# A change to a kernel

A Trainium2 kernel in raw Bass. Each change is traced through the code before it is run; then its result is given, and at the end why.

## The inputs

From the reference program:

~~~python
D_MODEL = 1024
BATCH = 1
SEQ = 256
DEPTH = 1
GRID_W = 64
CTX_LEN = 256
N_HEADS = 4
D_KEY = D_MODEL // 2
D_VAL = D_MODEL
HEAD_K = D_KEY // N_HEADS
HEAD_V = D_VAL // N_HEADS
DECAY_RANK = 16
DECAY_TAU = 16.0
CHUNK = 64
D_CONV = D_MODEL
CONV_W = 3
D_FF = ((-(-8 * D_MODEL // 3)) + 255) // 256 * 256
EPS = 1e-6
IN_SPLITS = (D_KEY, D_KEY, D_VAL, D_VAL, 2 * DECAY_RANK, D_CONV, D_CONV, D_CONV, D_MODEL, D_MODEL)
N_IN = sum(IN_SPLITS)
Q_BLOCK = 128
D_FF_2 = 2816
FFN_RES_WEIGHT = 0.5
ADA_SUBLAYERS = 3
ADA_WIDTH = ADA_SUBLAYERS * 3 * D_MODEL
MLA_HEADS = 8
MLA_Q_RANK = 256
MLA_KV_RANK = 128
MLA_NOPE = 64
MLA_ROPE = 32
MLA_V = 64
ROPE_THETA = 10000.0
CA_HEADS = 8
CA_HEAD_DIM = 64
CA_LEFT_CHUNKS = 8
CA_BAND = CA_LEFT_CHUNKS + 1
MAX_REL_DIST = 256
CA_WIDTH = CA_HEADS * CA_HEAD_DIM
MLA_OUT_WIDTH = MLA_HEADS * MLA_V
W_IN_COLS = MLA_Q_RANK + MLA_KV_RANK + MLA_ROPE + 3 * CA_WIDTH + 2 * D_MODEL
NEG_INF = -1e30
_drawn_inputs = setup_inputs
def setup_inputs(seed=0):
    out = dict(first_inputs(seed))
    for name, value in second_inputs(seed + 1).items():
        if name != "x":
            out[name + "_2"] = value
    return out
def setup_inputs(seed=0):
    import zlib
    import numpy as np
    out = dict(_drawn_inputs(seed))
    spreads = {}
    factors = {'ctx': 2.909,
     'c_ctx': 4.092,
     'b_ada': 4.261,
     'g_mix': 6.292,
     'w_dec_up': 3.168,
     'b_dec': 38.377,
     'g_head': 64.0,
     'g_ffn': 29.118,
     'g_final': 2.794,
     'mla_q_norm_2': 8.0,
     'mla_kv_norm_2': 3.252,
     'rel_bias_2': 4.617,
     'ffn2_norm_2': 3.999}
    for name, (base, spread) in spreads.items():
        noise = np.random.default_rng([zlib.crc32(name.encode()), seed]).standard_normal(out[name].shape)
        drawn = base * np.exp(spread * noise) if base else spread * noise
        out[name] = __import__('jax').numpy.asarray(drawn.astype(out[name].dtype))
    for name, factor in factors.items():
        out[name] = (out[name] * factor).astype(out[name].dtype)
    return out
~~~

## The kernel

This version passes the check below. Parts that the changes do not touch are left out, as marked.

~~~python
import math
from contextlib import ExitStack
import concourse.bass as bass
from concourse import mybir
F32 = mybir.dt.float32
F32R = mybir.dt.float32r
U32 = mybir.dt.uint32
I32 = mybir.dt.int32
ALU = mybir.AluOpType
ACT = mybir.ActivationFunctionType
AX = mybir.AxisListType
P = 128
D = 1024
T = 256
TT = T // P
KD = D // P
# ... lines 17 to 21 left out
DFF = 2816
NF = DFF // 256
# ... lines 24 to 29 left out
UC = 256
RING = 3
# ... lines 32 to 41 left out
N1, N2, NFF = len(P1), len(P2), 3 * NF
BASE_FFN = [N1, N1 + NFF, N1 + 2 * NFF + N2]
# ... lines 44 to 49 left out
    banks, held, before = [], {}, []
# ... lines 51 to 98 left out
LAST_STEPS = (0, NF - 4, NF - 3, NF - 2)
# ... lines 100 to 109 left out
def build(nc, a, out):
    with ExitStack() as ctx:
# ... lines 112 to 117 left out
        whi = [sb(f"whi{i}", [P, KD * UC], F32R) for i in range(RING)]
        wlo = [sb(f"wlo{i}", [P, KD * UC], F32R) for i in range(RING)]
# ... lines 120 to 122 left out
        B_hi = sb("B_hi", [P, KD, T], F32R)
        B_lo = sb("B_lo", [P, KD, T], F32R)
# ... lines 125 to 128 left out
        bank = [twin[i // 2][:, i % 2, :] for i in range(8)]
        def at(kb, words):
            return arena[:, int(kb * KB):int(kb * KB) + words]
        def at3(kb, *shape):
            n = math.prod(shape)
            v = at(kb, n)
# ... lines 135 to 189 left out
        k_tok = [at3(kb, TT, 2, P) for kb in (48, 50, 44, 46)]
        scT = [at3(68 + 2 * x, TT, 2, P) for x in range(2)]
        later_S = [[at(kb, 512) for kb in kbs] for kbs in ((32, 34, 36), (38, 8, 10))]
# ... lines 193 to 248 left out
        hi_ready = sem("hi_ready")
        lo_ready = sem("lo_ready")
        unit_used = sem("unit_used")
# ... lines 252 to 334 left out
        prod_done = sem("prod_done")
        bank_down = sem("bank_down")
# ... lines 337 to 349 left out
        flo_done = sem("flo_done")
# ... lines 351 to 380 left out
        def ring(u):
            return u % RING
# ... lines 383 to 396 left out
        def feed_forward_steps(eng, f, step):
            end = NF - 1 if f < 2 else NF - 4
            with eng.Fori(0, (end - 1) // 3) as j:
                for m in range(1, 4):
                    step((j, m), m)
            for i in range(end, NF - 1):
                step(i, i)
        def cview(w, c0, n=UC):
            return w.rearrange("(k p) n -> p k n", p=P)[:, :, c0:c0 + n]
        def unit_source(kind, n):
            w1, w2 = a["w_in"][0], a["w_in_2"][0]
            first = {"dd": (w1, DD0), "k": (w1, K0), "v": (w1, V0), "q": (w1, Q0), "g": (w1, G0), "cb": (w1, CB0),
# ... lines 409 to 413 left out
            if kind in first:
                w, c0 = first[kind]
# ... lines 416 to 436 left out
        def _(sp):
            def load_unit(u, kind, n):
                src, k, w = unit_source(kind, n)
                if u >= RING:
                    sp.wait_ge(lo_ready, u - RING + 1)
                dst = dd_w if kind == "dd" else raw[ring(u)][:, 0:k * w].rearrange("p (k w) -> p k w", k=k)
                sp.dma_start(dst, src).then_inc(landed[ring(u)], 16)
# ... lines 444 to 446 left out
            def load_ffn(f):
                w_in, w_out = ffn_w[f]
                u0 = BASE_FFN[f]
                w_in = w_in.rearrange("(k p) n -> p k n", p=P)
                w_out = w_out.rearrange("(k p) n -> p k n", p=P)
                def load(u, i, src, k):
                    sp.wait_ge(lo_ready, lin(3, i, u - RING + 1))
                    sp.dma_start(raw[ring(u)][:].rearrange("p (k w) -> p k w", k=k), src)\
                        .then_inc(landed[ring(u)], 16)
                def piece(a, i, b, n):
                    if isinstance(i, tuple):
                        return bass.ds(lin(a, i, b), n)
                    return slice(a * i + b, a * i + b + n)
                def step(i, m):
                    load(u0 + 2, i, w_in[:, :, piece(UC, i, UC, UC)], KD)
                    load(u0 + 3, i, w_in[:, :, piece(UC, i, DFF + UC, UC)], KD)
                    load(u0 + 4, i, w_out[:, piece(2, i, 0, 2), :], 2)
                    if f < 2:
                        n0 = NADA1 + NADAF * f
                        blk, c0 = ADA[n0 + m]
                        w = (a["w_ada"] if blk == 0 else a["w_ada_2"])[0].rearrange("(p k) n -> p k n", k=KD)
                        if n0 == NADA1 and m == 0:
                            sp.wait_ge(*ada_done(n0 - 1))
                        else:
                            sp.wait_ge(ada_mac, lin(KD, i, KD * ada_order(n0)))
                        sp.dma_start(ada_raw[:], w[:, :, piece(UC, i, c0 - UC * m, UC)]).then_inc(ada_landed, 16)
                    elif m in LAST_STEPS and i == m:
                        load_ada(ADA_LAST + LAST_STEPS.index(m))
                load(u0, 0, w_in[:, :, 0:UC], KD)
                load(u0 + 1, 0, w_in[:, :, DFF:DFF + UC], KD)
                step(0, 0)
                feed_forward_steps(sp, f, step)
                load(u0 + 3 * NF - 1, 0, w_out[:, 2 * (NF - 1):2 * NF, :], 2)
# ... lines 480 to 533 left out
        def norm_dest(n):
            return (B_hi, B_lo) if n == 0 else (A_hi, A_lo)
# ... lines 536 to 555 left out
        def gla_pass(g):
            d, p = divmod(g, 2)
# ... lines 558 to 574 left out
        def _(pool):
# ... lines 576 to 633 left out
            def load_ada(n):
                if n:
                    pool.wait_ge(*ada_done(n - 1))
                else:
                    pool.wait_ge(start_cols, 4)
                    pool.wait_ge(unit_used, 1)
# ... lines 640 to 682 left out
            for h in range(H2):
                pool.wait_ge(lo_ready, BASE_FFN[1] + 6 + 3 * h)
# ... lines 685 to 702 left out
        def _(act):
# ... lines 704 to 710 left out
            def split(u, i=0, count=1):
                if isinstance(i, int) and u + 3 * i >= UNITS:
                    return
                act.wait_ge(landed[ring(u)], landings(u, i))
                if not isinstance(i, int) or u + 3 * i >= RING:
                    act.wait_ge(unit_used, lin(3, i, u - RING + 1))
                run(whi[ring(u)][:], raw[ring(u)][:]).then_inc(hi_ready, count)
            def squares(n):
                for t in range(TT):
                    c = 2 * n + t
                    if n < 2:
                        act.wait_ge(x_in[n], 16)
                        run(wlo[1 + n][:, D * t:D * t + D], (ctxX if n == 0 else X)[:, t, :], ACT.Square,
# ... lines 724 to 734 left out
            def piece_squares(f):
                for t in range(TT):
                    for x in range(2):
                        j, cs = 2 * t + x, slice(512 * x, 512 * x + 512)
                        act.wait_ge(x_piece, 4 * f + j + 1)
                        run(XN[:, t, cs], X[:, t, cs], ACT.Square, scale=float(D) ** -0.5,
                            accum_out=part8[:, j:j + 1]).then_inc(sq_piece, 1)
                        if f == 0:
                            act.wait_ge(xg_piece, j + 1)
                            run(at(32 + 2 * j, 512), xg[:, t, cs], ACT.Square, scale=float(D) ** -0.5,
# ... lines 745 to 763 left out
            def start_quarter(q):
                h, ks = start_h[1][q], slice(2 * q, 2 * q + 2)
# ... lines 766 to 773 left out
                run(B_hi[:, ks, :], h).then_inc(hhi_done, 1)
                act.wait_ge(h_dve, q + 1)
                run(A_hi[:, ks, :], start_h[0][q]).then_inc(hhi_done, 1)
            def conv_high(n):
                act.wait_ge(v_done, n + 1)
                run(B_hi[:, 2 * n:2 * n + 2, :], uS.rearrange("p (m t) -> p m t", m=2)).then_inc(vhi_done, 1)
            def evac1(u):
# ... lines 781 to 783 left out
                act.wait_ge(unit_used, u + 1)
                two = slice(2 * n, 2 * n + 2)
# ... lines 786 to 806 left out
                elif kind in ("ga", "gb"):
                    run((siga if kind == "ga" else sigb)[:, two, :], b3[0], ACT.Sigmoid).then_inc(act_evac, 1)
                    if kind == "ga":
                        act.wait_ge(ont_tr, n + 1)
                        run(B_hi[:, two, :], bank[6 + n % 2][:].rearrange("p (m t) -> p m t", m=2))\
# ... lines 812 to 838 left out
            def decays(g):
# ... lines 840 to 842 left out
                lo, hi = slice(0, T - 1), slice(1, T)
# ... lines 844 to 875 left out
                    evac1(U_V)
                    decays(2)
                    decays(3)
                if u == U_V + 3:
                    for g in range(4):
                        ctx_key_tokens(g)
                if u == U_Q:
                    for g in range(4):
                        key_tokens(g)
            def gla_step(slot):
                if slot in (2, 3, 4):
                    scale_state(0, slot - 2)
                    scale_state(1, slot - 2)
                if slot in (9, 10, 11):
                    scale_state(2, slot - 9)
                    scale_state(3, slot - 9)
            def head_squares():
                act.wait_ge(ox_mm, 4)
                for t in range(TT):
                    for h in range(H1):
                        j = 4 * t + h
                        ins = run(at(52, 2048)[:, HV * j:HV * j + HV],
                                  bank[2 * t + h // 2][:, HV * (h % 2):HV * (h % 2) + HV], ACT.Square,
                                  accum_out=oss[:, j:j + 1])
                    ins.then_inc(osq_done, 1)
            def ffn(f):
                u0, n0 = BASE_FFN[f], NF * f
                def cross_part(i, u, b, o, done):
                    act.wait_ge(unit_used, lin(3, i, u))
                    run(pair3(o), twin[b // 2][:, :, T:2 * T]).then_inc(done, 1)
                def silu(i, u, b):
                    cross_part(i, u, b, aF, first_copy)
                    act.wait_ge(first_sum, lin(1, i, n0 + 1))
                    run(sF, sF, ACT.Silu).then_inc(silu_done, 1)
                    cross_part(i, u + 1, b + 2, bF, second_copy)
                def high(i, m):
                    act.wait_ge(prod_done, lin(1, i, n0 + 1))
                    run(hidden_part(B_hi, m), hF).then_inc(fhi_done, 1)
                def step(i, m):
                    silu(i, u0, 4) if m else silu(0, u0 + 1, 0)
                    split(u0 + 3, i)
                    high(i, m)
                    split(u0 + 4, i)
                    split(u0 + 5, i)
                split(u0 + 2)
# ... lines 921 to 928 stand in the diff
                f2 = "p t r -> p (t r)"
                run(sin.rearrange(f2), ang, ACT.Sin)
                run(cos.rearrange(f2), nrd, ACT.Sin).then_inc(trig_done, 1)
                def evac2(n2):
                    kind, n = P2[n2]
                    b = BANKS2[n2]
                    act.wait_ge(unit_used, BASE_P2 + n2 + 1)
                    two = slice(2 * n, 2 * n + 2)
                    b3 = bank[b[0]][:].rearrange("p (m t) -> p m t", m=2)
                    if kind == "ql":
                        for t in range(TT):
                            run(T0[:, QR * t:QR * t + QR], b3[:, t, :], ACT.Square, accum_out=ss2[:, t:t + 1])
                        run(qlS, b3).then_inc(act_evac, 1)
                    if kind == "kl":
                        for t in range(TT):
                            run(T1[:, KVR * t:KVR * t + KVR], b3[:, t, 0:KVR], ACT.Square,
                                accum_out=ss2[:, TT + t:TT + t + 1])
                        run(klS, b3[:, :, 0:KVR + ROPE]).then_inc(act_evac, 1)
                    if kind in ("cq", "ck"):
                        run((caq if kind == "cq" else cak)[:, two, :], b3).then_inc(act_evac, 1)
                    if kind == "cv":
                        run(cav[:, :, UC * n:UC * n + UC], b3).then_inc(act_evac, 1)
                    if kind == "uq":
                        for t in range(TT):
                            for x in range(2):
                                ins = run(qf[:, t, 4 * x:4 * x + 4, :],
                                          bank[2 * t + x][:, 0:384].rearrange("p (h d) -> p h d", h=4))
                        ins.then_inc(act_evac, 1)
                    if kind == "ukv":
                        for t in range(TT):
                            for x in range(2):
                                src = bank[2 * t + x][:].rearrange("p (h d) -> p h d", h=4)
                                run(kf[:, t, 4 * x:4 * x + 4, 0:NOPE], src[:, :, 0:NOPE])
                                dst = vm[:, t, 4 * x * VD:(4 * x + 4) * VD].rearrange("p (h d) -> p h d", h=4)
                                ins = run(dst, src[:, :, NOPE:NOPE + VD])
                        ins.then_inc(act_evac, 1)
                    if kind in ("ga2", "gb2"):
                        run((siga2 if kind == "ga2" else sigb2)[:, two, :], b3).then_inc(act_evac, 1)
                    if kind == "brb":
                        for x in range(2):
                            act.wait_ge(mg_done, 4 + 2 * n + x + 1)
                            k = 4 * n + 2 * x
                            run(A_hi[:, k:k + 2, :], siga2[:, k:k + 2, :]).then_inc(mghi_done, 1)
                for n2 in range(N2):
                    if P2[n2 - 1] == ("brb", 0):
# ... lines 974 to 978 left out
                    if n2 == 3:
# ... lines 980 to 987 left out
                        run(B_hi[:, 0:3, :], latF).then_inc(lat_hi, 1)
# ... lines 989 to 1023 left out
            def merge_high(kk, m):
# ... lines 1025 to 1028 left out
                run(B_hi[:, k:k + 2, :], b[:].rearrange("p (m t) -> p m t", m=2)).then_inc(ohi_done, 1)
# ... lines 1030 to 1078 left out
        def _(pe):
            def mm(o, l, r, start, stop, **kw):
                return nc.tensor.matmul(o, l, r, start=start, stop=stop, **kw)
            def three(o, w, x, stat_w, first, last, **kw):
                (wh, wl), (xh, xl) = w, x
                for j, (p, q) in enumerate(((wh, xh), (wh, xl), (wl, xh))):
                    l, r = (p, q) if stat_w else (q, p)
                    ins = mm(o, l, r, first and j == 0, last and j == 2, **kw)
                return ins
            def step_product(u, o, x, half, token_major, k, start, w0=None, check=True):
                s = ring(u)
                wh = whi[s][:].rearrange("p (k w) -> p k w", k=KD)
                wl = wlo[s][:].rearrange("p (k w) -> p k w", k=KD)
                ms = slice(P * half, P * half + P)
                if token_major:
                    w, xx = (wh[:, k, :], wl[:, k, :]), (x[0][:, k, ms], x[1][:, k, ms])
                else:
                    ws = ms if w0 is None else slice(w0, w0 + P)
                    w, xx = (wh[:, k, ws], wl[:, k, ws]), (x[0][:, k, :], x[1][:, k, :])
                return three(o, w, xx, not token_major, start, k == KD - 1, skip_group_check=not check)
# ... lines 1099 to 1102 left out
            def first_product(u, o, x, halves, token_major, low, before, w0=None):
                each = 1 if low is hlo_done else 2
                for b in range(KD // each):
                    pe.wait_ge(low, before + b + 1)
# ... lines 1107 to 1111 left out
            A, B = (A_hi, A_lo), (B_hi, B_lo)
# ... lines 1113 to 1135 left out
            def gate(r):
                g0 = GATE_UNITS[r]
                pe.wait_ge(*ada_done(g0 + 3))
                pe.wait_ge(gr_in, 16 * (r + 1))
                for x in range(2):
                    c = UC * ada_pos(g0) + 512 * x
                    ins = mm(bank[gate_bank(r) + x][:], ones[:], acc[:, c:c + 512], True, True)
                ins.then_inc(gr_mm, 1)
# ... lines 1144 to 1158 left out
            def decay_products(g0):
# ... lines 1160 to 1165 left out
                for g in (g0, g0 + 1):
                    d, p, order = gla_pass(g)
                    for h in range(2):
                        for i in range(4):
                            r, c = slice(32 * i, 32 * i + 32), HK * (2 * p + h)
# ... lines 1171 to 1191 left out
            def chunk_state(g, n):
# ... lines 1193 to 1195 left out
                rows = slice(off, off + CH)
# ... lines 1197 to 1222 left out
            def inside_chunks(g):
                d, p, order = gla_pass(g)
                pe.wait_ge(sc_ready, g + 1)
                for t in range(TT):
                    for h in range(2):
                        c = HV * (2 * p + h)
                        mm(bank[2 * t + p][:, HV * h:HV * h + HV], scT[g % 2][:, t, h, :], v_l[:, t, c:c + HV],
                           d == 0 and h == 0, False, skip_group_check=True)
            def between_chunks(g):
# ... lines 1232 to 1234 left out
                for t in range(TT):
                    for h in range(2):
                        for c in (2 * t, 2 * t + 1):
                            S = state(g, order.index(c))
                            off = CH * (c % 2)
                            ins = mm(bank[2 * t + p][off:off + CH, HV * h:HV * h + HV],
                                     q3[:, h, CH * c:CH * c + CH], S[:, HV * h:HV * h + HV], False, True,
                                     skip_group_check=True)
# ... lines 1243 to 1261 left out
                if slot in (2, 3, 4):
                    chunk_state(0, slot - 2)
                    chunk_state(1, slot - 2)
                if slot == 5:
                    scores(0)
                    scores(1)
                if slot == 6:
                    inside_chunks(0)
                    inside_chunks(1)
                if slot in (7, 8):
                    between_chunks(slot - 7)
                if slot in (9, 10, 11):
                    chunk_state(2, slot - 9)
                    chunk_state(3, slot - 9)
                if slot == 12:
                    scores(2)
                    scores(3)
                if slot == 13:
                    inside_chunks(2)
                    inside_chunks(3)
                if slot in (14, 15):
                    between_chunks(slot - 12)
            def ffn(f):
                u0, n0 = BASE_FFN[f], NF * f
                def up_step(u, b, half, k):
                    s = ring(u)
                    ws = slice(P * half, P * half + P)
                    wh = whi[s][:].rearrange("p (k w) -> p k w", k=KD)[:, k, ws]
                    wl = wlo[s][:].rearrange("p (k w) -> p k w", k=KD)[:, k, ws]
                    o = bank[b + half]
                    pair = A_both[:, k, :, :].rearrange("p s t -> p (s t)")
                    if k:
                        mm(o[:, 0:T], wl, A_hi[:, k, :], False, False, skip_group_check=True)
                        return mm(o[:], wh, pair, False, k == KD - 1, skip_group_check=True)
                    mm(o[:], wh, pair, True, False, skip_group_check=True)
                    return mm(o[:, 0:T], wl, A_hi[:, k, :], False, False, skip_group_check=True)
                def up(u, i, b):
                    pe.wait_ge(lo_ready, lin(3, i, u + 1))
                    for half in range(2):
                        for k in range(KD):
                            ins = up_step(u, b, half, k)
                    ins.then_inc(unit_used, 1)
                def first_up(u, b, before):
                    for k in range(KD):
                        pe.wait_ge(hlo_done, before + k + 1)
# ... lines 1307 to 1334 stand in the diff
                up(u0 + 2, 0, 4)
# ... lines 1336 to 1345 stand in the diff
                        kind, t, heads = JOBS[slot]
                        K = P * (t + 1)
                        if slot >= 2:
                            pe.wait_ge(js_sb, slot if slot == NJ - 1 else slot - 1)
                        for x, h in enumerate(heads):
                            if kind == "mla":
                                l, r = qT2[0:QH, h, P * t:P * t + P], kT2[0:QH, h, 0:K]
                            else:
                                rows = slice(64 * (h % 2), 64 * (h % 2) + 64)
                                l, r = caq[rows, h // 2, P * t:P * t + P], cak[rows, h // 2, 0:K]
                            ins = mm(bank[score_bank(slot)][:, K * x:K * x + K], l, r, True, True)
                        ins.then_inc(js_mm, 1)
                    if 2 <= slot < NJ + 2:
                        j = slot - 2
                        pe.wait_ge(jp_done, j + 1)
                        if j:
                            pe.wait_ge(jt_sb, j)
                        for c in range(4):
                            ins = nc.tensor.transpose(bank[7][:, P * c:P * c + P], Pb[j % 2][:, P * c:P * c + P], ident)
                        ins.then_inc(jt_mm, 1)
                    if 3 <= slot < NJ + 3:
                        j = slot - 3
                        kind, t, heads = JOBS[j]
                        pe.wait_ge(jt_sb, j + 1)
                        o = bank[t + 2 * (kind == "ca")]
                        v = vm if kind == "mla" else cav
                        for x, h in enumerate(heads):
                            for kt in range(t + 1):
                                c = P * (x * (t + 1) + kt)
                                ins = mm(o[:, VD * h:VD * h + VD], pT[j % 2][:, c:c + P], v[:, kt, VD * h:VD * h + VD],
                                         kt == 0, kt == t)
                        ins.then_inc(jo_mm, 1)
                def out_group(kk, m):
                    pe.wait_ge(osb_done, kk + 1)
                    b = bank[6] if kk == 0 else bank[m]
                    if kk == 0 and m == 0:
                        pe.wait_ge(js_sb, NJ)
                    if kk == 0 and m == 1:
                        pe.wait_ge(olo_done, 1)
                    o = osb if kk == 0 else osb2
                    for x in range(2):
                        for t in range(TT):
                            f0 = P * (2 * m + x)
                            ins = nc.tensor.transpose(b[:, T * x + P * t:T * x + P * t + P], o[:, t, f0:f0 + P], ident)
                    ins.then_inc(ot_tr, 1)
                for n2, (kind, n) in enumerate(P2):
                    u = BASE_P2 + n2
                    b = BANKS2[n2]
                    s = ring(u)
                    if (kind, n) == ("out2", 0):
                        gate(3)
                    pe.wait_ge(lo_ready, u + 1)
                    wait_banks(n2, BEFORE2[n2][:1] if (kind, n) == ("bra", 0) else BEFORE2[n2], EV2)
                    if kind in ("uq", "ukv"):
                        k0, nk, w = (0, 2, 768) if kind == "uq" else (2, 1, 1024)
                        pe.wait_ge(lat_lo, 1)
                        wh = whi[s][:, 0:nk * w].rearrange("p (k w) -> p k w", k=nk)
                        wl = wlo[s][:, 0:nk * w].rearrange("p (k w) -> p k w", k=nk)
                        for t in range(TT):
                            ts = slice(P * t, P * t + P)
                            for x in range(2):
                                cs = slice(x * w // 2, (x + 1) * w // 2)
                                for k in range(nk):
                                    ins = three(bank[2 * t + x][:, 0:w // 2], (wh[:, k, cs], wl[:, k, cs]),
                                                (B_hi[:, k0 + k, ts], B_lo[:, k0 + k, ts]), False,
                                                k == 0, k == nk - 1)
                        ins.then_inc(unit_used, 1)
                    elif kind in ("bra", "brb"):
# ... lines 1414 to 1416 left out
                        wh = whi[s][:].rearrange("p (k w) -> p k w", k=4)
                        wl = wlo[s][:].rearrange("p (k w) -> p k w", k=4)
                        for m in range(4):
                            if m == 2 and n == 0 and not kk:
                                wait_banks(n2, BEFORE2[n2][1:], EV2)
                            for k in range(4):
                                if m == 0 and n == 0 and k % 2 == 0:
                                    pe.wait_ge(olo_done, 2 * kk + k // 2 + 1)
                                cs = slice(P * m, P * m + P)
                                ins = three(bank[b[m // 2]][:, T * (m % 2):T * (m % 2) + T],
                                            (wh[:, k, cs], wl[:, k, cs]),
                                            (B_hi[:, 4 * kk + k, :], B_lo[:, 4 * kk + k, :]), True,
# ... lines 1429 to 1431 left out
                        ins.then_inc(unit_used, 1)
                    else:
                        first = {"ql": (hlo_done, low_count(4)), "out2": (mglo_done, 4)}
                        if kind in first and n == 0:
                            first_product(u, bank[b[0]], A, 2, True, *first[kind]).then_inc(unit_used, 1)
                            continue
                        for half in range(2):
# ... lines 1439 to 1441 left out
                            if half:
                                ins.then_inc(unit_used, 1)
# ... lines 1444 to 1490 left out
            def start_modulation(q):
# ... lines 1492 to 1495 left out
                for k in range(KD):
                    for i in range(4):
                        x, m = divmod(i, 2)
# ... lines 1499 to 1518 left out
            def decay_quarter(q):
# ... lines 1520 to 1530 left out
                if q == 3:
                    ins.then_inc(unit_used, 1)
            def key_part(q):
                if q == 0:
                    pe.wait_ge(lo_ready, 2)
# ... lines 1536 to 1543 left out
                if q == 3:
                    ins.then_inc(unit_used, 1)
# ... lines 1546 to 1574 left out
            for u, (kind, n) in enumerate(P1):
# ... lines 1576 to 1578 left out
                if kind == "mix_out" and n == 0:
                    gate(0)
                pe.wait_ge(lo_ready, u + 1)
                wait_banks(u, BEFORE1[u], EV1)
                x = B if kind in ("conv_out", "gla_out") else A
                first = {"conv_out": (vlo_done, 0), "gla_out": (onlo_done, 0), "mix_out": (mglo_done, 0)}
                if kind in first and n == 0:
                    first_product(u, bank[b[0]], x, 2, kind in TOKEN_MAJOR, *first[kind]).then_inc(unit_used, 1)
                    continue
                for half in range(2):
# ... lines 1589 to 1593 left out
                    if half:
                        ins.then_inc(unit_used, 1)
# ... lines 1596 to 1617 left out
        def _(dve):
# ... lines 1619 to 1625 left out
            def ts(o, x, s1, s2, op0, op1=ALU.bypass):
# ... lines 1627 to 1633 left out
            def split(u, i=0, count=1):
# ... lines 1635 to 1637 left out
                rest(wlo[ring(u)][:], raw[ring(u)][:], whi[ring(u)][:]).then_inc(lo_ready, count)
            def split_part(u, part):
                dve.wait_ge(hi_ready, u + 1)
                cs = slice(0, 3 * UC) if part == 0 else slice(3 * UC, KD * UC)
                ins = rest(wlo[ring(u)][:, cs], raw[ring(u)][:, cs], whi[ring(u)][:, cs])
                if part:
                    ins.then_inc(lo_ready, 1)
            def adapt(n, i, dst, blk):
# ... lines 1646 to 1648 left out
                for k in range(KD):
# ... lines 1650 to 1652 left out
                    else:
                        ins = ts(dst, ada_raw[:, k, :], c3[:, k, s:s + 1], None, ALU.mult)
                    ins.then_inc(ada_mac, 1)
            def adapt_half(n):
# ... lines 1657 to 1659 left out
                for k in range(4):
# ... lines 1661 to 1664 left out
                    else:
                        ins = ts(dst, ada_half[:, k, :], c, None, ALU.mult)
# ... lines 1667 to 1683 left out
            def norm(n):
                src, dst = (ctxX if n == 0 else xg if n == 3 else X), norm_source(n)
                for t in range(TT):
                    c = 2 * n + t
                    dve.wait_ge(rstd_done, c + 1)
                    ts(dst[:, t, :], src[:, t, :], rstd[:, c:c + 1], None, ALU.mult).then_inc(xn_done, 1)
# ... lines 1690 to 1692 left out
            def start_columns(q):
                k = slice(2 * q, 2 * q + 2)
# ... lines 1695 to 1707 left out
            def start_quarter(q):
                ks = slice(2 * q, 2 * q + 2)
# ... lines 1710 to 1712 left out
                for m in range(2):
                    k = 2 * q + m
                    ins = ts(start_h[0][q][:, m, :], bank[norm_bank(1, q)][:, T * m:T * m + T],
                             scale[:, 0, k:k + 1], shift[:, 0, k:k + 1], ALU.mult, ALU.add)
                ins.then_inc(h_dve, 1)
                for s, (hi, lo) in ((1, (B_hi, B_lo)), (0, (A_hi, A_lo))):
                    dve.wait_ge(hhi_done, 2 * q + (1 if s else 2))
                    rest(lo[:, ks, :], start_h[s][q], hi[:, ks, :]).then_inc(hlo_done, 2)
            def affine(n, k):
                return ts(HF[:, k, :], bank[norm_bank(n, k // 2)][:, k % 2 * T:k % 2 * T + T],
                          scale[:, 0, k:k + 1], shift[:, 0, k:k + 1], ALU.mult, ALU.add)
            def norm_low(n):
# ... lines 1725 to 1728 left out
                def low(k):
                    dve.wait_ge(hhi_done, norm_count(n, k))
                    if k % 4 >= 2:
                        dve.wait_ge(h_dve, h_count(n, k))
                    rest(lo[:, k, :], h[:, k, :], hi[:, k, :]).then_inc(hlo_done, 1)
                dve.wait_ge(as_done, n - 1)
                own(2)
                low(0)
                own(3)
                low(1)
                low(2)
                own(6)
                low(3)
                own(7)
                for k in range(4, KD):
                    low(k)
# ... lines 1745 to 1760 left out
            def conv_low(n):
                dve.wait_ge(vhi_done, n + 1)
                rest(B_lo[:, 2 * n:2 * n + 2, :], uS.rearrange("p (m t) -> p m t", m=2), B_hi[:, 2 * n:2 * n + 2, :])\
                    .then_inc(vlo_done, 1)
            def evac1(u):
                kind, n = P1[u]
                b = BANKS1[u]
                two = slice(2 * n, 2 * n + 2)
                b3 = bank[b[0]][:].rearrange("p (m t) -> p m t", m=2)
                if kind == "ch":
                    dve.wait_ge(unit_used, u + 1)
# ... lines 1772 to 1785 left out
                elif kind == "ga":
                    dve.wait_ge(onhi_done, n + 1)
                    rest(B_lo[:, two, :], bank[6 + n % 2][:].rearrange("p (m t) -> p m t", m=2), B_hi[:, two, :])\
# ... lines 1789 to 1792 left out
                elif kind == "gla_out":
                    T = (T0, T1)[n % 2]
                    T3 = T.rearrange("p (m t) -> p m t", m=2)
                    dve.wait_ge(unit_used, u + 1)
# ... lines 1797 to 1806 left out
            def residual(u, n, b, count, old):
                T = (T0, T1)[n % 2].rearrange("p (t d) -> p t d", t=TT)
                cs = slice(UC * n, UC * n + UC)
                dve.wait_ge(unit_used, u + 1)
                if n >= 2:
                    dve.wait_ge(x_part, n - 1 if old is Xr else n + 2)
                g = GR[:, cs].unsqueeze(1).to_broadcast([P, TT, UC])
# ... lines 1814 to 1817 left out
                tt(X[:, :, cs], old[:, :, cs], T, ALU.add).then_inc(x_part, 1)
            def last_residual(u, b, old):
                n = 3
                T3 = T1.rearrange("p (t d) -> p t d", t=TT)
                cs = slice(UC * n, UC * n + UC)
                dve.wait_ge(x_part, 2 if old is Xr else 5)
                for t in range(TT):
                    if t == 0:
                        dve.wait_ge(half_out, 1 if old is Xr else 2)
                    else:
                        dve.wait_ge(unit_used, u + 1)
                    ins = tt(T3[:, t, :], bank[1 if t else b][:, 0:UC], GR[:, cs], ALU.mult)
# ... lines 1830 to 1834 left out
                    tt(X[:, t, cs], old[:, t, cs], T3[:, t, :], ALU.add).then_inc(x_ready, 1)
            def log_decays(g0):
                for s in range(2):
                    dve.wait_ge(z_abs, 2 * g0 + 2 * s + 2)
                    for g in (g0, g0 + 1):
# ... lines 1840 to 1843 left out
                        for h in range(2):
                            col = VEC["b_dec"] + H1 * d + 2 * p + h
                            ins = ts(token_halves(M[:, h, :]), decay_part(g, s, h), vec[:, col:col + 1], 0.0,
                                     ALU.add, ALU.min)
                        ins.then_inc(z_min, 1)
            def sums(g):
# ... lines 1850 to 1873 left out
                mid, last = middle_and_last(d)
# ... lines 1875 to 1877 left out
                first, at_, of = (0, slice(1, 4), slice(0, 3)) if d == 0 else (3, slice(0, 3), slice(1, 4))
                nc.vector.tensor_copy(alpha[:, g, :, first:first + 1], B4[:, :, first, mid:mid + 1])
                tt(alpha[:, g, :, at_], D4[:, :, of, last], B4[:, :, at_, mid], ALU.add).then_inc(d_done, 1)
            def decayed_keys(g):
                d, p = divmod(g, 2)
# ... lines 1883 to 1885 left out
                lo, edge = (slice(0, T - 1), slice(T - 1, T)) if d == 0 else (slice(1, T), slice(0, 1))
# ... lines 1887 to 1894 left out
            def first_state(g):
# ... lines 1896 to 1898 left out
                for h in range(2):
                    hs = slice(HV * h, HV * h + HV)
                    ins = ts(Eb[g][:, hs], bank[6 + g % 2][:, hs], alpha[:, g, h, c:c + 1], None, ALU.mult)
# ... lines 1902 to 1946 left out
                    add_state(3, slot - 9)
                if slot == 12:
                    mask_scores(2)
                    mask_scores(3)
            def norm_heads():
                dve.wait_ge(gh_in, 16)
                for t in range(TT):
                    dve.wait_ge(orstd_done, t + 1)
                    for h in range(H1):
                        stt(on[:, t, HV * h:HV * h + HV], bank[2 * t + h // 2][:, HV * (h % 2):HV * (h % 2) + HV],
                            orstd[:, 4 * t + h:4 * t + h + 1], ghb, ALU.mult, ALU.mult).then_inc(on_done, 1)
            def ffn(f):
                u0, n0 = BASE_FFN[f], NF * f
                def product(i, b):
                    dve.wait_ge(first_copy, lin(1, i, n0 + 1))
                    if i != 0 or n0:
                        dve.wait_ge(prod_done, lin(1, i, n0))
                    tt(pair3(sF), pair3(aF), twin[b // 2][:, :, 0:T], ALU.add).then_inc(first_sum, 1)
                    dve.wait_ge(second_copy, lin(1, i, n0 + 1))
                    if i != 0 or n0:
                        dve.wait_ge(flo_done, lin(1, i, n0))
                    tt(pair3(hF), pair3(bF), twin[b // 2 + 1][:, :, 0:T], ALU.add).then_inc(second_sum, 1)
                    dve.wait_ge(second_sum, lin(1, i, n0 + 1))
                    dve.wait_ge(silu_done, lin(1, i, n0 + 1))
                    tt(hF, sF, hF, ALU.mult).then_inc(prod_done, 1)
                def low(i, m):
                    dve.wait_ge(fhi_done, lin(1, i, n0 + 1))
                    rest(hidden_part(B_lo, m), hF, hidden_part(B_hi, m)).then_inc(flo_done, 1)
                def step(i, m):
                    product(i, 4 if m else 0)
                    split(u0 + 3, i)
                    low(i, m)
                    split(u0 + 4, i)
                    if f < 2:
                        n1 = NADA1 + NADAF * f
                        if isinstance(i, int):
                            dst = acc[:, UC * (NADAF * f + i):UC * (NADAF * f + i) + UC]
                        else:
                            dst = acc[:, bass.ds(lin(UC, i, UC * NADAF * f), UC)]
                        adapt(n1, i, dst, ADA[n1 + m][0])
                    elif m in LAST_STEPS and i == m:
                        n1 = ADA_LAST + LAST_STEPS.index(m)
                        adapt(n1, 0, acc[:, UC * ada_pos(n1):UC * ada_pos(n1) + UC], ADA[n1][0])
                    split(u0 + 5, i)
                split(u0 + 2)
# ... lines 1992 to 1999 stand in the diff
                if f != 1:
                    dve.wait_ge(fin_in, 16 * (f // 2 + 1))
                for t in range(TT):
                    for x in range(2):
                        j, cs = 2 * t + x, slice(512 * x, 512 * x + 512)
                        if j < 3:
                            dve.wait_ge(bank_down, 3 * f + j + 1)
                        else:
                            dve.wait_ge(unit_used, u0 + 3 * NF)
                        link(stt(yF[j], bank[j][:], 0.5 if f else 1.0, GR[:, cs], ALU.mult, ALU.mult))
                        tt(X[:, t, cs], X[:, t, cs], yF[j], ALU.add).then_inc(x_piece, 1)
                        if f == 0:
                            dve.wait_ge(x_piece, 4 * f + j + 1)
                            tt(yF[j], X[:, t, cs], finrow[0][:, cs], ALU.mult).then_inc(xg_piece, 1)
            def scaled_rows():
                dve.wait_ge(xg_piece, 4)
                for t in range(TT):
                    dve.wait_ge(frs_done, t + 1)
                    ts(X[:, t, :], xg[:, t, :], rstd[:, 12 + t:13 + t], None, ALU.mult).then_inc(x_ready, 1)
            def output_rows():
                dve.wait_ge(x_piece, 12)
                for t in range(TT):
                    tt(xg[:, t, 512:D], X[:, t, 512:D], finrow[1][:, 512:D], ALU.mult).then_inc(xg_piece, 1)
                for t in range(TT):
                    dve.wait_ge(frs_done, 2 + t + 1)
                    dve.wait_ge(sq_piece, 8 + 2 * t + 1)
                    stt(XN[:, t, 0:512], X[:, t, 0:512], rstd[:, 14 + t:15 + t], finrow[1][:, 0:512], ALU.mult,
                        ALU.mult).then_inc(out_done, 1)
            def bias_col(n):
                blk, c0 = ADA[NORM_UNITS[n][0]]
                return (0 if blk == 0 else 48) + c0 // P
            def second():
                dve.wait_ge(pos_in, 16)
                dve.wait_ge(inv_done, 1)
                link(nc.vector.tensor_copy(posf, posi.bitcast(I32)))
                for t in range(TT):
                    ins = ts(ang[:, HR * t:HR * t + HR], inv, posf[:, t:t + 1], None, ALU.mult)
                link(ins)
                magic = 12582912.0
                link(ts(nrd, ang, 1.0 / (2 * math.pi), magic, ALU.mult, ALU.add))
                link(ts(nrd, nrd, magic, None, ALU.subtract))
                for part in TURN:
                    link(stt(ang, nrd, -part, ang, ALU.mult, ALU.add))
                link(ts(ang, ang, 3.1415925, -3.1415925, ALU.min, ALU.max))
                link(stt(nrd, ang, -1.0, ang, ALU.mult, ALU.max))
                ts(nrd, nrd, -1.0, math.pi / 2, ALU.mult, ALU.add).then_inc(ang_done, 1)
                def evac2(n2):
# ... lines 2047 to 2054 left out
                    if kind == "bra":
                        dve.wait_ge(gates_done, 1)
                        dve.wait_ge(unit_used, u + 1)
# ... lines 2058 to 2061 left out
                    if kind == "brb":
                        def merged_low(x):
                            k = slice(4 * n + 2 * x, 4 * n + 2 * x + 2)
# ... lines 2065 to 2067 left out
                        for x in range(2):
                            if x == 0:
                                dve.wait_ge(half_gate, n + 1)
                            else:
                                dve.wait_ge(unit_used, u + 1)
                            k = slice(4 * n + 2 * x, 4 * n + 2 * x + 2)
# ... lines 2074 to 2110 left out
                def job(j):
# ... lines 2112 to 2118 left out
                    if kind == "mla":
                        ins = ts(s3, b3, -(float(QH) ** -0.5), None, ALU.mult)
# ... lines 2121 to 2138 left out
                def merge_low(kk, m):
                    k = slice(4 * kk + 2 * m, 4 * kk + 2 * m + 2)
                    b = bank[6] if kk == 0 else bank[m]
                    dve.wait_ge(ohi_done, 2 * kk + m + 1)
                    rest(B_lo[:, k, :], b[:].rearrange("p (m t) -> p m t", m=2), B_hi[:, k, :]).then_inc(olo_done, 1)
                for n2 in range(N2):
# ... lines 2145 to 2148 left out
                    if n2 == 2:
                        for j, (v, w) in enumerate(((qlS, QR), (klS, KVR))):
                            dve.wait_ge(lat_rs, j + 1)
                            dve.wait_ge(act_evac, EV2[j][1])
                            for t in range(TT):
                                ins = ts(v[:, t, 0:w], v[:, t, 0:w], rs2[:, 2 * j + t:2 * j + t + 1], None, ALU.mult)
                            ins.then_inc(lat_n, 1)
                    if n2 == 3:
                        dve.wait_ge(lat_hi, 1)
                        rest(B_lo[:, 0:3, :], latF, B_hi[:, 0:3, :]).then_inc(lat_lo, 1)
# ... lines 2159 to 2235 left out
def turn_parts():
    left, parts = 2 * math.pi, []
    for _ in range(4):
        e = math.floor(math.log2(left))
        step = 2.0 ** (e - 7)
        p = math.floor(left / step) * step
# ... lines 2242 to 2264 left out
~~~

## The check

Each version is built for the chip and then run in the instruction-level simulator with its race detector on. The run must end, and the outputs must be finite and agree with the reference within bounds. A version can fail by a data race, a semaphore race, a deadlock, NaN or inf, wrong values, a read of memory that it has not written, or a refusal by the build. The simulator fills memory that was never written with NaN and refuses most reads of bytes that still belong to an earlier tile.

## Change 1, to the kernel above

~~~diff
--- before.py
+++ after.py
@@ -921,8 +921,11 @@
                 step(0, 0)
                 feed_forward_steps(act, f, step)
                 silu(NF - 1, u0, 4)
+                if f == 0:
+                    high(NF - 1, NF - 1)
                 split(u0 + 3 * NF)
-                high(NF - 1, NF - 1)
+                if f:
+                    high(NF - 1, NF - 1)
                 split(u0 + 3 * NF + 1)
             def second():
                 act.wait_ge(ang_done, 1)
@@ -1307,28 +1310,46 @@
                         for half in range(2):
                             ins = up_step(u, b, half, k)
                     ins.then_inc(unit_used, 1)
+                def down_bank(u, m, j, first, last):
+                    s = ring(u)
+                    wh = whi[s][:].rearrange("p (k w) -> p k w", k=2)
+                    wl = wlo[s][:].rearrange("p (k w) -> p k w", k=2)
+                    t, x = divmod(j, 2)
+                    ts, cs = slice(P * t, P * t + P), slice(512 * x, 512 * x + 512)
+                    for k in range(2):
+                        kb = 2 * (m % 3) + k
+                        ins = three(bank[j][:], (wh[:, k, cs], wl[:, k, cs]), (B_hi[:, kb, ts], B_lo[:, kb, ts]),
+                                    False, first and k == 0, last and k == 1, skip_group_check=True)
+                    if last and j < 3:
+                        ins.then_inc(bank_down, 1)
+                    return ins
                 def down(u, i, m, first, last):
                     pe.wait_ge(lo_ready, lin(3, i, u + 1))
                     pe.wait_ge(flo_done, lin(1, i, n0 + 1))
-                    s = ring(u)
-                    wh = whi[s][:].rearrange("p (k w) -> p k w", k=2)
-                    wl = wlo[s][:].rearrange("p (k w) -> p k w", k=2)
-                    for t in range(TT):
-                        for x in range(2):
-                            for k in range(2):
-                                ts, cs = slice(P * t, P * t + P), slice(512 * x, 512 * x + 512)
-                                kb = 2 * (m % 3) + k
-                                ins = three(bank[2 * t + x][:], (wh[:, k, cs], wl[:, k, cs]),
-                                            (B_hi[:, kb, ts], B_lo[:, kb, ts]), False,
-                                            first and k == 0, last and k == 1, skip_group_check=True)
-                            if last and 2 * t + x < 3:
-                                ins.then_inc(bank_down, 1)
+                    for j in range(4):
+                        ins = down_bank(u, m, j, first, last)
                     ins.then_inc(unit_used, 1)
+                def last_downs():
+                    ua, ub = u0 + 3 * NF - 4, u0 + 3 * NF - 1
+                    pe.wait_ge(lo_ready, ua + 1)
+                    pe.wait_ge(flo_done, n0 + NF - 1)
+                    for j in range(3):
+                        down_bank(ua, NF - 2, j, False, False)
+                    pe.wait_ge(prod_done, n0 + NF)
+                    gate((1, 2, 4)[f])
+                    pe.wait_ge(lo_ready, ub + 1)
+                    pe.wait_ge(flo_done, n0 + NF)
+                    down_bank(ub, NF - 1, 0, False, True)
+                    down_bank(ub, NF - 1, 1, False, True)
+                    down_bank(ua, NF - 2, 3, False, False).then_inc(unit_used, 1)
+                    down_bank(ub, NF - 1, 2, False, True)
+                    down_bank(ub, NF - 1, 3, False, True).then_inc(unit_used, 1)
                 def step(i, m):
                     pe.wait_ge(prod_done, lin(1, i, n0 + 1))
                     up(u0 + 2, i, 4)
                     up(u0 + 3, i, 6)
-                    down(u0 + 4, i, m, False, False)
+                    if f or i != NF - 2:
+                        down(u0 + 4, i, m, False, False)
                 pe.wait_ge(lo_ready, u0 + 1)
                 first_up(u0, 0, low_count(2 + f + (f == 2)))
                 up(u0 + 1, 0, 2)
@@ -1336,10 +1357,18 @@
                 up(u0 + 3, 0, 6)
                 pe.wait_ge(prod_done, n0 + 1)
                 down(u0 + 4, 0, 0, True, False)
-                feed_forward_steps(pe, f, step)
-                pe.wait_ge(prod_done, n0 + NF)
-                gate((1, 2, 4)[f])
-                down(u0 + 2, NF - 1, NF - 1, False, True)
+                if f:
+                    feed_forward_steps(pe, f, step)
+                    pe.wait_ge(prod_done, n0 + NF)
+                    gate((1, 2, 4)[f])
+                    down(u0 + 2, NF - 1, NF - 1, False, True)
+                else:
+                    with pe.Fori(0, 2) as j:
+                        for m in range(1, 4):
+                            step((j, m), m)
+                    for i in range(NF - 4, NF - 1):
+                        step(i, i)
+                    last_downs()
             def second():
                 def job(slot):
                     if slot < NJ:
@@ -1992,8 +2021,11 @@
                 step(0, 0)
                 feed_forward_steps(dve, f, step)
                 product(NF - 1, 4)
+                if f == 0:
+                    low(NF - 1, NF - 1)
                 split(u0 + 3 * NF)
-                low(NF - 1, NF - 1)
+                if f:
+                    low(NF - 1, NF - 1)
                 r = (1, 2, 4)[f]
                 gate_row(r)
                 dve.wait_ge(gr_done, r + 1)
~~~

### Trace

1. Diff by hunk.
 - ACT `ffn`, f=0: `high(NF-1, NF-1)` (writes B_hi, increments fhi_done) moves ahead of `split(u0 + 3 * NF)`.
 - PE: `down_bank` holds the body of one output bank j (banks 0..3, slot `ring(u)` of whi/wlo, B_hi/B_lo, bank_down). `down` loops over it.
 - PE: new `last_downs` uses units ua and ub, and waits on lo_ready, flo_done and prod_done. It runs the gate, then increments bank_down and unit_used.
 - PE `step`: for f=0, i=NF-2 the down is skipped. The tail for f=0 becomes a 2-trip loop plus three static steps plus `last_downs()`.
 - DVE `ffn`, f=0: `low(NF-1, NF-1)` (B_lo, flo_done) moves ahead of `split(u0 + 3 * NF)`.

2. Constants: DFF=2816, NF=11, NFF=33, RING=3. For f=0, u0=BASE_FFN[0]=N1 and n0=0. Taking `lin(a, i, b)` as a*i+b matches its use in the printed load code.

3. The `down` refactor. The old loops ran t, x, k, and the new ones run j=2t+x, then k. With `divmod(j, 2)` the order is the same: bank 2t+x, kb = 2*(m%3)+k, and the same start and stop flags. The increment on `last and j < 3` is the old `2*t+x < 3`. For f=1 and f=2 nothing changes.

4. Loop trips. The old f=0 loop had end=10 and (10-1)//3 = 3 trips, so i=1..9. The new one has 2 trips (i=1..6) and static 7, 8, 9. In the loop i is a tuple, so `i != NF - 2` is true and the down is emitted; at static i=9 it is skipped. ACT and DVE still run three trips, and their counts line up with i=1..9.

5. Which unit does the skipped down consume? At i=9, `down(u0 + 4, i, ...)` names unit u0+4+27 = u0+31. The loader agrees: `load(u0 + 4, i, w_out[:, piece(2, i, 0, 2), :], 2)` puts w_out rows for hidden block 9 in unit u0+31. The last unit is `load(u0 + 3 * NF - 1, ...)` = u0+32, for hidden block 10.

6. What does `last_downs` name? `ua, ub = u0 + 3 * NF - 4, u0 + 3 * NF - 1` gives ua = u0+29 and ub = u0+32. Unit u0+32 is right. Unit u0+29 is `load(u0 + 2, 9, w_in[...])`, the first-half w_in columns for hidden block 10, already consumed by `up(u0 + 2, 9, 4)`. Is the offset harmless through the modulus? (u0+29)%3 = (u0+2)%3, while (u0+31)%3 = (u0+1)%3. The slots differ. The slot read is the one shared by units 29 and 32.

7. What orders the reads of that slot against its refill? ACT in step(9) runs `split(u0 + 3, i)`, `high`, `split(u0 + 4, i)`, then `split(u0 + 5, i)`, which is unit u0+32. Its guard is `unit_used, lin(3, i, u - RING + 1)` = 27 + u0+5-2 = u0+30. That value arrives when `up(u0+29)` finishes. ACT then writes whi[(u0+2)%3], and DVE writes wlo of the same slot after hi_ready.
 PE, after `up(u0+29)` and `up(u0+30)`, waits `lo_ready, ua + 1` = u0+30 and `flo_done, n0 + NF - 1` = 10, then issues `down_bank(ua, NF-2, j)` for j=0..2, reading whi and wlo of that same slot.

8. Can one of PE's waits order those reads after ACT's write? `up(u0+30)` waits lo_ready u0+31, the split of unit 30, earlier than ACT's split of 32. flo_done 10 comes from DVE `low(9)`, which follows fhi_done 10 from ACT `high(9)`, also before split 31 and split 32. lo_ready u0+30 is older still. The first wait covering split 32 is `lo_ready, ub + 1` = u0+33, after the three bank groups.
 Can ACT's write be held until they finish? Its only PE guard is unit_used u0+30, and those groups increment nothing; the next increment is `down_bank(ua, NF-2, 3)`. raw is filled by the loader on lo_ready u0+30, also independent of them. Nothing orders the two accesses in either direction: PE reads and ACT/DVE writes of the same SBUF bytes race. The Trainium skill's overview says engines run unsynchronised except through semaphores.

9. Values besides. Even if the old bytes survive, banks 0..2 get w_in data times hidden 9. Bank 3, after lo_ready u0+33, reads unit 32's w_out rows for block 10 against hidden 9. All four banks would be numerically wrong. Unit 31's data is never read.

10. Could a hang come first? PE needs prod_done 11. DVE `product(10)` needs first_copy and second_copy from ACT `silu(NF - 1, u0, 4)`, whose waits on PE are unit_used u0+30 and u0+31; both come from the ups. ACT must pass split 32 before it (unit_used u0+30, met). ACT split 31 needs unit_used u0+29, met by the up-to-unit-28 increments. `high(10)` needs prod_done 11, and `low(10)` needs fhi_done 11; neither now sits behind split 33, and split 33's only wait on PE is unit_used u0+31. PE's `lo_ready u0+33` comes from DVE step 9. split 34 needs unit_used u0+32, given by `down_bank(ua, ..., 3)`. No cycle shows here. The ADA and gate internals are left out.

11. B_hi reuse. Hidden 10 writes kb 2,3 (10%3=1) and hidden 9 sits in kb 0,1. The delayed down of 9 does not meet `high(10)`. Kb 2,3 last held hidden 7. Its down is unit u0+25, and PE passes it before `up(u0+29)`, on which the silu chain for product 10 depends. That is closed by the `unit_used` wait in `cross_part`. PSUM banks 0..3 stay PE's until bank_down. bank_down comes from j=0, 1, 2 of ub in order, and bank 3 is released by unit_used u0+33, matching DVE's `u0 + 3 * NF`.

12. Weighing. The unit number u0+29 in place of u0+31 gives an unordered read of a ring slot being refilled, in every schedule's ordering graph. Wrong values follow too, but only at the output comparison. The race is met first, during the first feed-forward. The forecast is a data race on whi/wlo slot (u0+2)%3.

Verdict before the run: it fails with a data race (chance of passing: 2 in 100).

### Result

The version failed with a data race.

~~~text
RaceCondition: Single-core race (core 0)
READ(whi2) without proper synchronization with prior op WRITE(whi2) which is Activation instruction #305, but this READ is only synchronized with Activation instructions through #303.
Prior Instruction I-1455 : ACT Activation wait:S[unit_used]>=R[Activation_tmp_1452] out=[dt.float32r@whi2_set:[[2048, 128], [1, 2048]]] in=[dt.float32@raw2_set:[[2048, 128], [1, 2048]], 0, 1, 0] func=ActivationFunctionType.Copy  update:S[hi_ready]++1
Current Instruction I-5991 :  PE Matmult wait:S[flo_done]>=10 out=[dt.float32@twin0_set:[[1024, 128], [1, 512]]] in=[dt.float32r@whi2_set:[[2048, 128], [1, 512]], dt.float32r@B_hi_set:[[2048, 128], [1, 128]]] start_tensor_calc=False stop_tensor_calc=False tile_size=(128, 128) tile_position=(0, 0) 
~~~

## Trying a fix

Steps 6 to 8 found this: `ua` is u0+29, so the PE Matmult waiting for flo_done 10 reads whi2, which ACT #305 refills for unit u0+32; PE is synchronized only through #303. `ua` must be u0+31, whose slot is not refilled before bank 3's delayed increment.

~~~diff
--- before.py
+++ after.py
@@ -1331,5 +1331,5 @@
                     ins.then_inc(unit_used, 1)
                 def last_downs():
-                    ua, ub = u0 + 3 * NF - 4, u0 + 3 * NF - 1
+                    ua, ub = u0 + 3 * NF - 2, u0 + 3 * NF - 1
                     pe.wait_ge(lo_ready, ua + 1)
                     pe.wait_ge(flo_done, n0 + NF - 1)
~~~

`lo_ready` is now awaited at u0+32, covering both split halves of unit 31. Its slot's next writer is split u0+34, held by `unit_used` u0+32, which follows the last read of unit 31. Block 9 then meets its own w_out rows. The delayed increment is the risk: left-out ACT or DVE code may wait on it in a cycle. The printed order gives none, because PE needs only split 32, hidden 10 and the gate first. Chance of passing: 90 in 100.

The patched version passed the check.

The passing run confirms that with `ua` at u0+31 the race is gone, and that the cycle over the delayed `unit_used` increment, which the try named as its risk, does not occur; the patched version was not run on a chip. The patch cures the fault and adds no wait beyond the shifted `lo_ready` count. It gives up no part of the change, and the printed lines show no second place to mend.

## Why change 1 failed

The deciding rule comes from the code: every PE read of a ring slot of whi and wlo for unit u must be ordered after the slot's fill for u and before its refill for the next unit, and the only PE guard on that refill is a `unit_used` count. Before the change, `down(u0 + 4, i, m, False, False)` at i=9 kept to it: the wait and the slot both came from the loader's own unit number, and the increment that frees that slot followed the reads.

A chip would be harmed too: engines are ordered only by semaphores, as the Trainium skill's overview states, and even without the overlap the code multiplies the wrong weights (not run).

The trace in hindsight. The trace's forecast was right. Step 6 found the wrong unit, and steps 7 and 8 the missing order that the message reports. One detail of step 8 is false: the first PE wait that covers ACT's split of unit u0+32 is `pe.wait_ge(prod_done, n0 + NF)`, not `lo_ready` u0+33, because `prod_done` 11 needs `silu_done` 11, which ACT posts after that split. Both waits stand after the three bank groups, so the race is unaffected. Step 9's second fault, wrong products in all four banks, was not seen in a run; the patched version lacks it, since `ua` there is u0+31. Step 10's doubt about a hang is eased by the patched version, which keeps the moved `high`, `low` and split order and ended its run. Step 10 left the gate and ADA internals open: PE's `gate` is printed, but `ada_done`, `gate_bank` and DVE's `gate_row` are not. Step 11 takes the hidden-block placement from PE's printed `kb`, while `hidden_part` itself is not printed.

To carry over. When a deferred use of a ring unit is renamed with a constant offset, recompute the unit number from the loader's call. Then check that some chain of waits orders its slot's next refill after the deferred reads; here that is the `unit_used` increment posted after them.
